# A change to a kernel

A Trainium2 kernel in raw Bass. Each change is traced through the code before it is run; then its result is given, and at the end why.

## The inputs

From the reference program:

~~~python
D_MODEL = 1024
BATCH = 1
SEQ = 256
DEPTH = 2
N_A_LAYERS = DEPTH // 2
N_B_LAYERS = DEPTH - N_A_LAYERS
LRU_WIDTH = 1280
LRU_BLOCK = 256
LRU_HEADS = LRU_WIDTH // LRU_BLOCK
CONV_WIDTH = 4
LRU_C = 8.0
N_HEADS = 8
N_KV_HEADS = 4
HEAD_DIM = 128
KV_GROUP = N_HEADS // N_KV_HEADS
MOBA_BLOCK = 256
MOBA_TOPK = 3
Q_CHUNK = 16
REL_BUCKETS = 32
REL_MAX_DIST = 128
D_FF = -(-8 * D_MODEL // (3 * 256)) * 256
RMS_EPS = 1e-6
NEG_INF = -1e30
PLE_DIM = 256
D_MIX = D_MODEL
MLA_HEADS = 8
MLA_NOPE = 64
MLA_ROPE = 32
MLA_V = 64
Q_LORA = 256
KV_LORA = 128
DIL_HEADS = 8
DIL_HEAD_DIM = 64
DIL_CONFIGS = ((128, 1), (512, 4), (2048, 16))
D_FF_2 = 2816
MACARON = 0.5
ROPE_THETA = 10000.0
EPS = 1e-6
Q_BLOCK = 128
NEG = -1e30
N_NORMS = 8
MLA_WIDTH = MLA_HEADS * MLA_V
DIL_WIDTH = DIL_HEADS * DIL_HEAD_DIM
N_IN = Q_LORA + KV_LORA + MLA_ROPE + 3 * DIL_WIDTH
_drawn_inputs = setup_inputs
def setup_inputs(seed=0):
    out = dict(first_inputs(seed))
    for name, value in second_inputs(seed + 1).items():
        if name != "x":
            out[name + "_2"] = value
    return out
def setup_inputs(seed=0):
    import zlib
    import numpy as np
    out = dict(_drawn_inputs(seed))
    spreads = {}
    factors = {'norm_mix': 8.0,
     'norm_ffn': 6.23,
     'lru_b_gates': 8.0,
     'kv_mod_b': 3.214,
     'kv_norm': 8.0,
     'rel_bias': 3.537,
     'q_norm_2': 8.0,
     'kv_norm_2': 4.403,
     'group_out_norm_2': 3.312}
    for name, (base, spread) in spreads.items():
        noise = np.random.default_rng([zlib.crc32(name.encode()), seed]).standard_normal(out[name].shape)
        drawn = base * np.exp(spread * noise) if base else spread * noise
        out[name] = __import__('jax').numpy.asarray(drawn.astype(out[name].dtype))
    for name, factor in factors.items():
        out[name] = (out[name] * factor).astype(out[name].dtype)
    return out
~~~

## The kernel

This version passes the check below. Parts that the changes do not touch are left out, as marked.

~~~python
import math
from contextlib import ExitStack
import numpy as np
import concourse.bass as bass
from concourse import mybir
F32 = mybir.dt.float32
F32R = mybir.dt.float32r
I32 = mybir.dt.int32
ALU = mybir.AluOpType
ACT = mybir.ActivationFunctionType
P = 128
S = 256
D = 1024
CH = D // P
# ... lines 15 to 17 left out
LCH = LRU // P
LHEADS = 5
HEADS = 8
# ... lines 21 to 47 left out
RING = 3
MOD_GROUPS = 7
MOD_RING = 2
G_MIX0, G_A0, G_B0, G_KV, G_MIX1, G_A1, G_B1 = range(MOD_GROUPS)
N_MIX0, N_FFN0, N_KV, N_FFN1, N_FIN = range(5)
L_PRE1, L_POST1, L_PREMIX, L_QLAT, L_KVLAT, L_GMLA, L_GDIL, L_POSTMIX, L_PRE2, L_POST2, L_PREPLE, L_POSTPLE = range(12)
# ... lines 54 to 56 left out
APPLY_CHUNKS = [CH] * 5 + [8, 8, 2, 1, 4, 4, 8, 8] * LAYERS2
def before(counts, n):
    return sum(counts[:n])
def norm2(l, k):
    return 5 + 12 * l + k
def apply2(l, k):
    return 5 + 8 * l + k
def norm_at(n):
    return {L_KVLAT: 2, L_GDIL: 4}.get((n - 5) % 12, 0) if n >= 5 else 0
def base2(l, k=0):
    return B_L2 + l * PER_L2 + k
# ... lines 68 to 74 stand in the diff
    COL_AT[_name] = _n
    _n += _k
NCOLS = _n
def build(nc, stream, mods, x_t, cols_d, onehot, rb_t, masks, pos, p_t, out_t):
    scratch = nc.dram_tensor("bias_rows", (HEADS, P, 512), F32, kind="Internal").ap()
    with ExitStack() as ctx:
        def sb(name, shape, dt=F32):
            return ctx.enter_context(nc.sbuf_tensor(name, shape, dt))
        def sem(name):
            return ctx.enter_context(nc.semaphore(name))
        bank = [ctx.enter_context(nc.psum_tensor(f"bank{i}", [P, 512], F32)) for i in range(8)]
# ... lines 86 to 106 left out
        shared = sb("shared", [P, 4 * 2048])
        mod_raw = shared[:, 0:4096].rearrange("p (r n) -> p r n", r=2)
        mod_acc = shared[:, 4096:8192].rearrange("p (r n) -> p r n", r=2)
        f = shared[:, 0:2048].rearrange("p (c s) -> p c s", c=CH)
# ... lines 111 to 121 stand in the diff
            v = work[:, at:at + n]
            if len(shape) == 2:
                v = v.rearrange("p (a b) -> p a b", a=shape[0])
            elif len(shape) == 3:
                v = v.rearrange("p (a b c) -> p a b c", a=shape[0], b=shape[1])
            return v
        y_br = area(0, LCH, S)
        xc = area(2560, LCH, S)
        r_g = area(5120, LCH, S)
        i_g = area(7680, LCH, S)
        rbb = area(5120, HEADS, P)
        bias_rows = area(6144, HEADS, 512)
        onehot_sb = area(10240, 512)
        gate_s = area(0, 2, 512)
        hid = area(1024, 2, 512)
        q_a = area(0, CH, S)
# ... lines 138 to 160 stand in the diff
        xp = sb("xp", [P, 2, 2, S + 3])
        rb_sb = sb("rb_sb", [32, HEADS])
        def col(name, k):
            return cols[:, COL_AT[name] + k:COL_AT[name] + k + 1]
        def modcol(g, k):
            return modc[:, 16 * g + k:16 * g + k + 1]
        s_cols, s_x, s_rb, s_oh = sem("cols_landed"), sem("x_landed"), sem("rb_landed"), sem("onehot_landed")
        landed = [sem(f"slab_landed{r}") for r in range(RING)]
        mod_landed = [sem(f"mod_landed{r}") for r in range(MOD_RING)]
        s_late = sem("late_landed")
        s_rows = sem("bias_rows_stored")
        s_bias = sem("bias_landed")
        s_out = sem("out_stored")
        hi_ready, lo_ready, slab_done = sem("hi_ready"), sem("lo_ready"), sem("slab_done")
        bank_done = sem("bank_done")
        sq_ready, stat_ready, var_ready, rs0_ready = sem("sq_ready"), sem("stat_ready"), sem("var_ready"), sem("rs0_ready")
        newton, rstd_ready = sem("newton"), sem("rstd_ready")
        nt_ready, nh_ready, nl_ready = sem("normed_ready"), sem("normed_hi_ready"), sem("normed_lo_ready")
        x_ready, f_ready, f_scaled = sem("x_ready"), sem("f_ready"), sem("f_scaled")
        silu_done, hid_done, hh_ready, hl_ready = sem("silu_done"), sem("hid_done"), sem("hid_hi_ready"), sem("hid_lo_ready")
        const_ready = sem("const_ready")
        ident0 = sem("ident_zeroed")
        rbb_ready = sem("rbb_ready")
        row_mm, row_ev = sem("bias_row_made"), sem("bias_row_copied")
        cs_ready = sem("cs_ready")
        mod_step, mod_red, modc_ready = sem("mod_step"), sem("mod_reduced"), sem("modc_ready")
        acc_zero = sem("acc_zero")
        scale_ready = sem("scale_ready")
        half_ready = sem("half_ready")
        lam_act, lam_dve = sem("lambda_act"), sem("lambda_dve")
        pad_zero = sem("pad_zero")
        xbr_ready, conv_step, conv_done, y_ready = sem("xbr_copied"), sem("conv_step"), sem("conv_done"), sem("gelu_ready")
        xch_ready, xcl_ready = sem("conv_hi_ready"), sem("conv_lo_ready")
        gate_done, gates_ready = sem("gates_made"), sem("gates_ready")
        bi_ready, decay_ready = sem("gated_input_ready"), sem("decay_ready")
        mult2_step, mult2_ready, mult_ready = sem("mult2_step"), sem("mult2_ready"), sem("mult_ready")
        scan_step, z_ready, zh_ready, zl_ready = sem("scan_step"), sem("z_ready"), sem("z_hi_ready"), sem("z_lo_ready")
# ... lines 198 to 203 stand in the diff
        pg_ready = sem("ple_gate_ready")
        block = ctx.enter_context(nc.Block())
        U_LRU, U_FFN0, U_MOBA, U_FFN1, U_FIN = range(5)
        def u2(l, k):
# ... lines 208 to 210 left out
        def _(sp):
# ... lines 212 to 215 left out
            with sp.Fori(1, SLABS // RING) as i:
                for r in range(RING):
                    src = stream[bass.ds(i * RING + r, 1)].rearrange("a p n -> p (a n)")
                    split = sp.snap(i * RING + (r - RING + 1))
                    sp.wait_ge(lo_ready, split)
                    sp.dma_start(raw[:, r, :], src).then_inc(landed[r], 16)
# ... lines 222 to 229 left out
        def _(pool):
# ... lines 231 to 239 left out
            with pool.Fori(1, 8 * MOD_GROUPS // MOD_RING) as i:
                for r in range(MOD_RING):
                    src = mods[bass.ds(i * MOD_RING + r, 1)].rearrange("a p n -> p (a n)")
                    used = pool.snap(i * MOD_RING + (r - MOD_RING + 1))
                    pool.wait_ge(mod_step, used)
                    pool.dma_start(mod_raw[:, r, :], src).then_inc(mod_landed[r], 16)
            pool.wait_ge(mod_red, MOD_GROUPS)
# ... lines 247 to 252 stand in the diff
                pe.matmul(out, w_h, v_h, start=start, stop=False, skip_group_check=True)
                pe.matmul(out, w_h, v_l, start=False, stop=False, skip_group_check=True)
                return pe.matmul(out, w_l, v_h, start=False, stop=stop, skip_group_check=True)
# ... lines 256 to 304 left out
            def ffn(i, b, ap):
                f0 = FJ * i
                def group(j, ready, slot, chunk_ready=None, j_par=None):
                    par = j_par
                    for k, out in enumerate((bank[par], bank[2 + par])):
# ... lines 310 to 312 left out
                        feature_slab(slot + k, out, chunk_ready if k == 0 else None).then_inc(slab_done, 1)
                def down(j, ready, slot, par, first=False, last=False):
                    pe.wait_ge(lo_ready, ready)
                    pe.wait_ge(hl_ready, j + (f0 + 1))
                    sums_slab(slot, hid_hi[:, par], hid_lo[:, par], first, last).then_inc(slab_done, 1)
# ... lines 318 to 328 left out
            def attention(heads, qk, pv, o0):
                n = len(heads)
                def score(k):
                    if k >= 2:
                        pe.wait_ge(sc_done, heads[k] - 1)
# ... lines 334 to 337 left out
                            mm = pe.matmul(out, lhs, rhs, start=(t == 0 and i == 0), stop=(i == len(parts) - 1), skip_group_check=True)
                    mm.then_inc(qk_done, 1)
                def turn(k):
# ... lines 341 to 347 stand in the diff
                def weigh(k):
                    pe.wait_ge(pt_done, heads[k] + 1)
# ... lines 350 to 356 stand in the diff
                    if 0 <= k < n:
                        turn(k)
                    if k >= 1:
# ... lines 360 to 371 left out
            for i in range(10):
                s = B_WIN + i
                need_slab(s)
                if i in (0, 1):
                    pe.wait_ge(row_ev, HEADS)
# ... lines 377 to 380 left out
                feature_slab(s, bank[i % 4], before(APPLY_CHUNKS, A_MIX0) if i == 0 else None).then_inc(slab_done, 1)
            for hd in range(LHEADS):
# ... lines 383 to 386 left out
                for k in range(2):
# ... lines 388 to 394 left out
                    mm.then_inc(slab_done if k == 1 and hd in GATE_ENDS else gate_done, 1)
# ... lines 396 to 398 left out
            for i in range(LHEADS):
                need_slab(B_LOUT + i)
                pe.wait_ge(zl_ready, i + 1)
                sums_slab(B_LOUT + i, a_hi[:, 2 * i:2 * i + 2], a_lo[:, 2 * i:2 * i + 2], i == 0, i == LHEADS - 1).then_inc(slab_done, 1)
# ... lines 403 to 407 left out
            for i in range(4):
# ... lines 409 to 415 left out
                mm.then_inc(slab_done, 1)
            for i in range(4):
                need_slab(B_Q + i)
                pe.wait_ge(qkv_act, i + 1)
                feature_slab(B_Q + i, bank[i], before(APPLY_CHUNKS, A_MIX1) if i == 0 else None).then_inc(slab_done, 1)
            pe.wait_ge(qkv_act, 8)
# ... lines 422 to 426 left out
            for i in range(4):
                need_slab(B_O + i)
                pe.wait_ge(o_done, 2 * i + 2 if i else HEADS)
                sums_slab(B_O + i, a_hi[:, 2 * i:2 * i + 2], a_lo[:, 2 * i:2 * i + 2], i == 0, i == 3).then_inc(slab_done, 1)
# ... lines 431 to 433 left out
            for l in range(LAYERS2):
# ... lines 435 to 439 left out
                d0, c0 = 8 * l, 8 + 8 * l
                for i in range(8):
                    need_slab(b + i)
                    if i in (4, 5, 6, 7):
                        pe.wait_ge(qkv_dve, d0 + i - 3)
# ... lines 445 to 448 left out
                    mm.then_inc(slab_done, 1)
# ... lines 450 to 455 left out
                pe.wait_ge(qkv_dve, d0 + 5)
                feature_slab(sC, bank[0], None, 1, P).then_inc(up_done, 1)
                at = before(APPLY_CHUNKS, apply2(l, LA_KVLAT))
                pe.wait_ge(nl_ready, at + 1)
                pe.wait_ge(qkv_dve, d0 + 6)
                lat_h, lat_l = hid_hi[:, 0, 0, :], hid_lo[:, 0, 0, :]
                for k in range(2):
                    if k == 1:
                        pe.wait_ge(qkv_act, c0 + 1)
# ... lines 465 to 468 left out
                for t in range(2):
                    wh, wl = weights(sC, 1024 + 512, 512)
                    tk = slice(t * P, (t + 1) * P)
# ... lines 472 to 474 left out
                mm.then_inc(slab_done, 1)
                need_slab(sQ)
                at = before(APPLY_CHUNKS, apply2(l, LA_QLAT))
                pe.wait_ge(nl_ready, at + 2)
                pe.wait_ge(qkv_act, c0 + 2)
                for k, out in enumerate((bank[3], bank[6], bank[7], bank[0])):
                    if k == 3:
                        pe.wait_ge(qkv_dve, d0 + 7)
# ... lines 483 to 488 left out
                mm.then_inc(slab_done, 1)
                pe.wait_ge(qkv_act, c0 + 8)
                pe.wait_ge(qkv_dve, d0 + 8)
                def qk(k, t):
# ... lines 493 to 503 stand in the diff
                    r = slice(64 * (h % 2), 64 * (h % 2) + 64)
                    gate = 8 + 8 * l + k // 2 - 1 if k >= 4 and k % 2 == 0 else None
                    return lambda kt: v[:, kt, h * 64:(h + 1) * 64], bank[4 + (k // 2) % 2][r, 0:256], gate
                attention([HEADS + 16 * l + k for k in range(16)], qk, pv, 0)
                norm_stat(norm2(l, L_GMLA), 0)
                norm_stat(norm2(l, L_GDIL), 1)
                for i in range(4):
                    need_slab(base2(l, M_OUT) + i)
                    pe.wait_ge(nl_ready, before(APPLY_CHUNKS, apply2(l, LA_GMLA)) + 2 * i + 2)
                    sums_slab(base2(l, M_OUT) + i, a_hi[:, 2 * i:2 * i + 2], a_lo[:, 2 * i:2 * i + 2], i == 0, i == 3).then_inc(slab_done, 1)
# ... lines 514 to 524 left out
                mm.then_inc(slab_done, 1)
                norm_stat(norm2(l, L_PREPLE), 1)
                for i in range(4):
# ... lines 528 to 530 left out
                    feature_slab(base2(l, M_PGATE) + i, bank[i], before(APPLY_CHUNKS, apply2(l, LA_PREPLE)) if i == 0 else None).then_inc(slab_done, 1)
                norm_stat(norm2(l, L_POSTPLE), 0)
        @block.scalar
        def _(act):
            made = [0]
            def split_to(n):
                for s in range(made[0], min(n, SLABS)):
                    act.wait_ge(landed[s % RING], 16 * (s // RING + 1))
                    if s >= RING:
                        act.wait_ge(slab_done, s - RING + 1)
                    act.copy(w_hi[:, s % RING, :], raw[:, s % RING, :]).then_inc(hi_ready, 1)
                made[0] = max(made[0], min(n, SLABS))
            def squares(n, src, ready):
                for c in range(NORM_CHUNKS[n]):
                    ready(c)
                    act.activation(sq[:, norm_at(n) + c, :], src(c), ACT.Square).then_inc(sq_ready, 1)
# ... lines 547 to 549 left out
            def normed_hi(ap, out, shift=None, free=None, at=0):
                if free is not None:
                    act.wait_ge(slab_done, free)
                for c in range(APPLY_CHUNKS[ap]):
                    act.wait_ge(nt_ready, before(APPLY_CHUNKS, ap) + c + 1)
                    if shift is None:
                        ins = act.copy(out(c), sq[:, at + c, :])
                    else:
                        ins = act.activation(out(c), sq[:, c, :], ACT.Identity, bias=shift(c))
                    ins.then_inc(nh_ready, 1)
# ... lines 560 to 619 left out
            for i in range(5):
# ... lines 621 to 626 left out
                sums = bank[i % 4]
                act.copy(xp[:, i % 2, :, 3:S + 3], sums[:, :].rearrange("p (c s) -> p c s", c=2))
                for m in range(2):
                    c = 2 * i + m
                    ins = act.activation(xc[:, c, :], sums[:, m * S:(m + 1) * S], ACT.Identity,
                                         scale=col("conv_w", 3 * LCH + c), bias=col("conv_b", c))
                ins.then_inc(xbr_ready, 1)
                split_to(s + 4)
            for i in range(5):
                s = B_WIN + 5 + i
                act.wait_ge(slab_done, s + 1)
# ... lines 638 to 640 left out
            act.wait_ge(slab_done, B_GATE)
            for hd in range(LHEADS):
                act.wait_ge(conv_done, hd + 1)
                act.copy(a_hi[:, 2 * hd:2 * hd + 2, :], xc[:, 2 * hd:2 * hd + 2, :]).then_inc(xch_ready, 1)
            act.wait_ge(s_rows, 16)
            for hd in range(LHEADS):
                for k, dst in enumerate((r_g, i_g)):
                    if k == 1 and hd in GATE_ENDS:
                        act.wait_ge(slab_done, B_GATE + hd // 2 + 1)
                    else:
                        act.wait_ge(gate_done, 2 * hd + k + 1 - sum(h < hd for h in GATE_ENDS))
                    for m in range(2):
                        c = 2 * hd + m
                        ins = act.activation(dst[:, c, :], bank[(2 * hd + k) % 4][:, m * S:(m + 1) * S], ACT.Sigmoid,
                                             bias=col("b_gates", k * LCH + c))
                    ins.then_inc(gates_ready, 1)
            act.wait_ge(lam_dve, LAM_STEPS)
            for hd in range(LHEADS):
                act.wait_ge(bi_ready, hd + 1)
                for c in (2 * hd, 2 * hd + 1):
                    act.activation(xc[:, c, :], r_g[:, c, :], ACT.Exp, scale=lam[:, 6, c:c + 1])
                    ins = act.activation(r_g[:, c, :], r_g[:, c, :], ACT.Tanh, scale=lam[:, 7, c:c + 1])
                ins.then_inc(decay_ready, 1)
# ... lines 664 to 667 left out
            for hd in range(LHEADS):
                act.wait_ge(z_ready, hd + 1)
                act.copy(a_hi[:, 2 * hd:2 * hd + 2, :], i_g[:, 2 * hd:2 * hd + 2, :]).then_inc(zh_ready, 1)
# ... lines 671 to 683 left out
            for i in range(4):
                act.wait_ge(slab_done, B_KV + i + 1)
                dst = k_a[:, 2 * i:2 * i + 2, :] if i < 2 else v_a[:, :, 256 * (i - 2):256 * (i - 1)]
                act.copy(dst, bank[i][:, :].rearrange("p (c s) -> p c s", c=2)).then_inc(qkv_act, 1)
# ... lines 688 to 690 left out
            for i in range(4):
                act.wait_ge(slab_done, B_Q + i + 1)
                act.activation(q_a[:, 2 * i:2 * i + 2, :], bank[i][:, :].rearrange("p (c s) -> p c s", c=2), ACT.Copy,
                               scale=P ** -0.5).then_inc(qkv_act, 1)
                split_to(B_Q + i + 4)
            def attention(heads, copy_out=None):
                n = len(heads)
                def exps(k):
                    h = heads[k]
# ... lines 700 to 706 stand in the diff
                    ins.then_inc(exp_done, 1)
                def turned(k):
                    h = heads[k]
# ... lines 710 to 716 stand in the diff
                    if k + 2 < n:
                        exps(k + 2)
                    if copy_out is not None and k >= 1:
                        copy_out(k - 1)
            def moba_out(h):
                act.wait_ge(pv_done, h + 1)
                act.copy(a_hi[:, h, :], bank[4 + h % 2][:, 0:256]).then_inc(oh_done, 1)
            attention(list(range(HEADS)), moba_out)
# ... lines 725 to 736 left out
            for l in range(LAYERS2):
# ... lines 738 to 740 left out
                if l == 0:
                    for k in range(4):
                        act.wait_ge(trig_step, TRIG_AT[k])
                        act.activation(rope[:, k, :], red[:, k % 2, :], ACT.Sin).then_inc(trig_act, 1)
# ... lines 745 to 748 left out
                x_norm(norm2(l, L_PREMIX), u2(l, 0))
                normed_hi(apply2(l, LA_PREMIX), a_out)
                split_to(b + 3)
                c0, d0 = 8 + 8 * l, 8 * l
# ... lines 753 to 762 stand in the diff
                rsqrt(norm2(l, L_KVLAT))
                normed_hi(apply2(l, LA_KVLAT), lambda c: hid_hi[:, 0, 0, :], at=2)
                act.wait_ge(slab_done, b + 8)
                act.copy(v_dil[:, :, 256:512], bank[3][:, :].rearrange("p (c s) -> p c s", c=2)).then_inc(qkv_act, 1)
                split_to(b + 11)
                for k in range(2):
                    act.wait_ge(up_done, UP2 * l + 2 + k)
                    act.copy(k_nope[:, 2 * k:2 * k + 2, :], bank[1 + k][:, :].rearrange("p (c s) -> p c s", c=2)).then_inc(qkv_act, 1)
                act.wait_ge(up_done, UP2 * l + 4)
                act.copy(v_mla[:, 0, :], bank[4][:, :]).then_inc(qkv_act, 1)
                act.wait_ge(slab_done, b + 9)
                act.copy(v_mla[:, 1, :], bank[5][:, :]).then_inc(qkv_act, 1)
# ... lines 775 to 782 stand in the diff
                o0 = 8 + 8 * l
                squares(norm2(l, L_GMLA), lambda c: f[:, c, :], lambda c: act.wait_ge(o_done, o0 + 8))
                squares(norm2(l, L_GDIL), lambda c: f[:, 4 + c, :], lambda c: None)
# ... lines 786 to 788 left out
                normed_hi(apply2(l, LA_GDIL), lambda c: a_hi[:, 4 + c, :], at=4)
# ... lines 790 to 796 left out
                act.wait_ge(slab_done, bf + 3 * FJ)
                act.copy(hid_hi[:, 1], ptok[:, l]).then_inc(ph_ready, 1)
# ... lines 799 to 803 left out
                for i in range(4):
                    act.wait_ge(slab_done, base2(l, M_PGATE) + i + 1)
# ... lines 806 to 811 left out
        def _(dve):
# ... lines 813 to 815 left out
            def split_to(n):
                for s in range(made[0], min(n, SLABS)):
                    dve.wait_ge(hi_ready, s + 1)
                    dve.tensor_tensor(w_lo[:, s % RING, :], raw[:, s % RING, :], w_hi[:, s % RING, :].bitcast(F32),
                                      ALU.subtract).then_inc(lo_ready, 1)
                made[0] = max(made[0], min(n, SLABS))
            def mod(g, kc):
# ... lines 823 to 825 left out
                if kc == 0:
                    if g >= 2:
                        dve.wait_ge(mod_red, g - 1)
                    ins = dve.tensor_scalar(acc, mod_raw[:, s % MOD_RING, :], cs[:, 0:1], None, ALU.mult)
                else:
                    dve.wait_ge(mod_step, s)
                    ins = dve.scalar_tensor_tensor(out=acc, in0=mod_raw[:, s % MOD_RING, :], scalar=cs[:, kc:kc + 1], in1=acc,
                                                   op0=ALU.mult, op1=ALU.add)
                ins.then_inc(mod_step, 1)
                steps[0] += 1
            def mod_columns(g, b):
                dve.wait_ge(mod_red, g + 1)
                at = COL_AT["mod_b"] + 16 * g
                dve.tensor_tensor(modc[:, 16 * g:16 * g + 16], bank[b][:, 0:16], cols[:, at:at + 16], ALU.add).then_inc(modc_ready, 1)
            def scale_of(k, g, at, gain):
                dve.wait_ge(modc_ready, g + 1)
                dve.scalar_tensor_tensor(out=scale1[:, CH * k:CH * k + CH], in0=modc[:, 16 * g + at:16 * g + at + CH], scalar=1.0,
                                         in1=cols[:, gain:gain + CH], op0=ALU.add, op1=ALU.mult).then_inc(scale_ready, 1)
            def root(n, b, features):
                dve.wait_ge(stat_ready, n + 1)
                dve.tensor_scalar(var[:, :], bank[b][:, 0:S], 1.0 / features, EPS, ALU.mult, ALU.add).then_inc(var_ready, 1)
                dve.wait_ge(rs0_ready, n + 1)
                dve.scalar_tensor_tensor(out=nwt[:, :], in0=rs0[:, :], scalar=-0.5, in1=rs0[:, :], op0=ALU.mult, op1=ALU.mult).then_inc(newton, 1)
# ... lines 849 to 853 left out
            def normed(ap, n, src, gain, hi, lo, shift=None, at=0):
                a0, m = before(APPLY_CHUNKS, ap), APPLY_CHUNKS[ap]
                def low(c):
                    dve.wait_ge(nh_ready, a0 + c + 1)
                    if shift is None:
                        ins = dve.tensor_tensor(lo(c), sq[:, at + c, :], hi(c).bitcast(F32), ALU.subtract)
                    else:
                        ins = dve.scalar_tensor_tensor(out=lo(c), in0=sq[:, at + c, :], scalar=shift(c), in1=hi(c).bitcast(F32),
# ... lines 862 to 961 left out
            at = COL_AT["lambda"]
# ... lines 963 to 967 left out
            for l in range(LAYERS2):
                for k in range(2):
                    at = COL_AT["gains2"] + 64 * l + CH * (1 + 4 * k)
# ... lines 971 to 977 left out
            for i in range(5):
                s = B_WIN + i
                dve.wait_ge(xbr_ready, i + 1)
                for k in range(3):
                    for m in range(2):
# ... lines 983 to 985 left out
                        ins = dve.scalar_tensor_tensor(out=xc[:, c, :], in0=xp[:, i % 2, m, k:k + S], scalar=col("conv_w", k * LCH + c),
# ... lines 987 to 994 left out
            for hd in range(LHEADS):
                dve.wait_ge(xch_ready, hd + 1)
                dve.tensor_tensor(a_lo[:, 2 * hd:2 * hd + 2, :], xc[:, 2 * hd:2 * hd + 2, :], a_hi[:, 2 * hd:2 * hd + 2, :].bitcast(F32),
                                  ALU.subtract).then_inc(xcl_ready, 1)
            for hd in range(LHEADS):
                h2 = slice(2 * hd, 2 * hd + 2)
                dve.wait_ge(gates_ready, 2 * hd + 2)
                dve.tensor_tensor(i_g[:, h2, :], i_g[:, h2, :], xc[:, h2, :], ALU.mult).then_inc(bi_ready, 1)
# ... lines 1003 to 1007 left out
            for hd in range(LHEADS):
                h2, tmp = slice(2 * hd, 2 * hd + 2), sq[:, 2 * (hd % 4):2 * (hd % 4) + 2, :]
                dve.wait_ge(decay_ready, hd + 1)
                dve.tensor_tensor(tmp, xc[:, h2, :], xc[:, h2, :], ALU.mult).then_inc(mult2_step, 1)
                dve.wait_ge(mult2_step, hd + 1)
                dve.scalar_tensor_tensor(out=r_g[:, h2, :], in0=tmp, scalar=1.0, in1=r_g[:, h2, :], op0=ALU.add, op1=ALU.mult).then_inc(mult2_ready, 1)
            def z_low(hd):
                h2 = slice(2 * hd, 2 * hd + 2)
                dve.wait_ge(zh_ready, hd + 1)
                dve.tensor_tensor(a_lo[:, h2, :], i_g[:, h2, :], a_hi[:, h2, :].bitcast(F32), ALU.subtract).then_inc(zl_ready, 1)
            for hd in range(LHEADS):
                h2 = slice(2 * hd, 2 * hd + 2)
                dve.wait_ge(mult_ready, hd + 1)
                dve.tensor_tensor(i_g[:, h2, :], i_g[:, h2, :], r_g[:, h2, :], ALU.mult).then_inc(scan_step, 1)
                dve.wait_ge(scan_step, 2 * hd + 1)
                for c in (2 * hd, 2 * hd + 1):
                    ins = dve.tensor_tensor_scan(r_g[:, c, :], xc[:, c, :], i_g[:, c, :], 0.0, ALU.mult, ALU.add)
                ins.then_inc(scan_step, 1)
                dve.wait_ge(scan_step, 2 * hd + 2)
                dve.tensor_tensor(i_g[:, h2, :], r_g[:, h2, :], y_br[:, h2, :], ALU.mult).then_inc(z_ready, 1)
# ... lines 1028 to 1055 left out
            def attention(heads, add, copy_out):
                n = len(heads)
                def scores(k):
                    h = heads[k]
# ... lines 1060 to 1073 stand in the diff
                    for t, (lo, hi) in enumerate(((0, P), (P, 384))):
                        ins = dve.tensor_scalar(pr[:, h % 2, lo:hi], pr[:, h % 2, lo:hi], rsum[:, h % 2, t:t + 1], None, ALU.mult)
                    ins.then_inc(pn_done, 1)
                for k in range(-3, n + 1):
# ... lines 1078 to 1083 left out
            def moba_out(h):
                dve.wait_ge(oh_done, h + 1)
                dve.tensor_tensor(a_lo[:, h, :], bank[4 + h % 2][:, 0:256], a_hi[:, h, :].bitcast(F32), ALU.subtract).then_inc(o_done, 1)
# ... lines 1087 to 1105 left out
            for c in range(CH):
                dve.scalar_tensor_tensor(out=x[:, c, :], in0=x[:, c, :], scalar=col("final_norm", c), in1=rstd[:, N_FIN % 2, :],
                                         op0=ALU.mult, op1=ALU.mult).then_inc(x_ready, 1)
# ... lines 1109 to 1112 left out
            def post(l, k, n, b, gain):
                root(n, b, D)
                p = 4 * l + k
                def add(c):
                    dve.wait_ge(f_scaled, CH * p + c + 1)
                    dve.tensor_tensor(x[:, c, :], x[:, c, :], f[:, c, :], ALU.add).then_inc(x_ready, 1)
                for c in range(CH):
                    dve.scalar_tensor_tensor(out=f[:, c, :], in0=f[:, c, :], scalar=gain(c), in1=rstd[:, n % 2, :],
                                             op0=ALU.mult, op1=ALU.mult).then_inc(f_scaled, 1)
# ... lines 1122 to 1126 left out
            def link(ins):
                trig[0] += 1
                ins.then_inc(trig_step, 1)
                dve.wait_ge(trig_step, trig[0])
            def rope_tables():
                dve.wait_ge(s_late, 48)
                link(dve.tensor_copy(pos_f, pos_i))
                for kind, inv in enumerate(("inv_mla", "inv_dil")):
                    link(dve.tensor_scalar(ang, pos_f, col(inv, 0), None, ALU.mult))
                    for k in range(2):
# ... lines 1137 to 1139 left out
                        link(dve.tensor_scalar(t, ang, 1.0 / TWO_PI, 0.25 if k == 0 else 0.0, ALU.mult, ALU.add))
                        link(dve.tensor_scalar(t, t, MAGIC, -MAGIC, ALU.add, ALU.add))
                        link(dve.scalar_tensor_tensor(out=r, in0=t, scalar=-C1, in1=ang, op0=ALU.mult, op1=ALU.add))
                        link(dve.scalar_tensor_tensor(out=r, in0=t, scalar=-C2, in1=r, op0=ALU.mult, op1=ALU.add))
                        link(dve.scalar_tensor_tensor(out=r, in0=t, scalar=-C3, in1=r, op0=ALU.mult, op1=ALU.add))
                        link(dve.tensor_scalar(r, r, math.pi / 2 if k == 0 else 0.0, PI_SAFE, ALU.add, ALU.min))
                        link(dve.tensor_scalar(r, r, -PI_SAFE, None, ALU.max))
# ... lines 1147 to 1152 stand in the diff
                ins.then_inc(rope_step, 1)
                return n_rope[0]
            def scaled(out, src, scale, table):
                return rlink(dve.scalar_tensor_tensor(out=out, in0=src, scalar=scale, in1=table, op0=ALU.mult, op1=ALU.mult))
            def place_free(taken):
# ... lines 1158 to 1174 stand in the diff
                split_to(base2(l) + 3)
                if l == 0:
                    rope_tables()
                ffn(2 + 2 * l, base2(l))
                b = base2(l, M_MIX)
                split_to(b + 2)
                take_sums(l, 0, 4 + 3 * l, b - 1)
                dve.wait_ge(half_ready, 2 * LAYERS2)
                post(l, 0, norm2(l, L_POST1), 0, lambda c: half_g[:, 16 * l + c:16 * l + c + 1])
                root(norm2(l, L_PREMIX), 1, D)
# ... lines 1185 to 1191 stand in the diff
                dve.wait_ge(slab_done, b + 2)
                scaled(kr, bank[1][:, S:2 * S], 1.0, rope[:, 0, :])
                dve.tensor_copy(kv_lat[:, 0, :], bank[1][:, 0:S]).then_inc(qkv_dve, 1)
# ... lines 1195 to 1201 stand in the diff
                       lambda c: a_hi[:, 8 + c, :], lambda c: a_lo[:, 8 + c, :])
                split_to(b + 10)
                root(norm2(l, L_KVLAT), 7, P)
                normed(apply2(l, LA_KVLAT), norm2(l, L_KVLAT), lambda c: kv_lat[:, c, :], lambda c: col("kv_norm2", l + c),
                       lambda c: hid_hi[:, 0, 0, :], lambda c: hid_lo[:, 0, 0, :], None, 2)
                split_to(b + 11)
                dve.wait_ge(up_done, UP2 * l + 1)
# ... lines 1209 to 1215 stand in the diff
                for m in range(2):
                    scaled(rt[:, m, :], bank[7][:, m * S:(m + 1) * S], 96 ** -0.5, rope[:, 0, :])
                for m in range(2):
                    n = scaled(rt[:, 2 + m, :], bank[0][:, m * S:(m + 1) * S], 96 ** -0.5, rope[:, 1, :])
                dve.wait_ge(rope_step, n)
                dve.tensor_tensor(q_rope[:, :, :], rt[:, 0:2, :], rt[:, 2:4, :], ALU.add).then_inc(qkv_dve, 1)
                split_to(b + 13)
                def pair_out(k):
                    if k % 2:
                        h = HEADS + 16 * l + k
                        dve.wait_ge(pv_done, h + 1)
                        dve.tensor_copy(f[:, (k // 2 + 4) % 8, :], bank[4 + (k // 2) % 2][:, 0:256]).then_inc(o_done, 1)
# ... lines 1228 to 1242 left out
                dve.tensor_tensor(hid_lo[:, 1], ptok[:, l], hid_hi[:, 1].bitcast(F32), ALU.subtract).then_inc(pl_ready, 1)
# ... lines 1244 to 1246 left out
                root(norm2(l, L_PREPLE), 1, D)
                normed(apply2(l, LA_PREPLE), norm2(l, L_PREPLE), x_src, gain2(l, 6), a_h, a_l)
                split_to(bf + 3 * FJ + 4)
                for i in range(4):
                    dve.wait_ge(pg_ready, 4 * l + i + 1)
                    dve.tensor_tensor(f[:, 2 * i:2 * i + 2, :].rearrange("p c s -> p (c s)"), bank[4 + i][:, :], gate_s[:, i % 2, :],
                                      ALU.mult).then_inc(f_ready, 1)
# ... lines 1254 to 1260 stand in the diff
TRIG_AT = [9, 16, 24, 31]
UP2 = 6
def conv_count(i, k, m):
    return 5 * i + 2 * k + m + 1
def wide(w):
    return w.reshape(-1, P, w.shape[1]).transpose(1, 0, 2).reshape(P, -1)
def stream_slabs(a):
    win = a["lru_w_in"][0]
    for at in (LRU, 0):
# ... lines 1270 to 1276 left out
    for w in (a["w_kv"], a["attn_w_q"][0]):
        for i in range(4):
            yield wide(w[:, 256 * i:256 * (i + 1)])
    yield from tall(a["attn_w_o"][0])
    yield from ffn_slabs(a["ffn_w_gate"][1], a["ffn_w_up"][1], a["ffn_w_down"][1])
    for l in range(LAYERS2):
        yield from ffn_slabs(a["ffn_gate_2"][l, 0], a["ffn_up_2"][l, 0], a["ffn_down_2"][l, 0])
        w = a["w_in_2"][l]
        kr, rot = w[:, 384:416], np.concatenate([w[:, 400:416], w[:, 384:400]], axis=1)
# ... lines 1286 to 1294 stand in the diff
        yield np.concatenate([wide(np.concatenate([rot] * 4, axis=1)), up], axis=1)
        q = a["w_q_up_2"][l].reshape(256, HEADS, 96)
        slots = [4 * c + next(h for h in range(4) if rope_slot(h) == s) for c in range(2) for s in range(4)]
        pairs = q[:, slots, 64:]
        turned = np.concatenate([pairs[:, :, 16:], pairs[:, :, :16]], axis=2)
        yield wide(np.concatenate([q[:, :, :64].reshape(256, 512), pairs.reshape(256, 256), turned.reshape(256, 256)], axis=1))
        yield from tall(a["w_out_2"][l])
        yield from ffn_slabs(a["ffn_gate_2"][l, 1], a["ffn_up_2"][l, 1], a["ffn_down_2"][l, 1])
# ... lines 1303 to 1320 left out
    for pair in ([0], [1], [2], [3, 4], [5], [6]):
# ... lines 1322 to 1324 left out
def columns(a):
    def cut(v):
        return v.reshape(-1, P).T
    inv_m = (10000.0 ** (-np.arange(0, 32, 2, dtype=np.float32) / np.float32(32))).astype(np.float32)
    inv_d = (10000.0 ** (-np.arange(0, 64, 2, dtype=np.float32) / np.float32(64))).astype(np.float32)
    parts = {
        "c": cut(a["c"]), "norm_mix": cut(a["norm_mix"]), "norm_ffn": cut(a["norm_ffn"]), "kv_norm": cut(a["kv_norm"]),
        "final_norm": cut(a["final_norm"]), "gains2": cut(a["norm_gains_2"]), "q_norm2": cut(a["q_norm_2"]),
        "kv_norm2": cut(a["kv_norm_2"]), "group2": cut(a["group_out_norm_2"]), "conv_w": cut(a["lru_conv_w"]),
        "conv_b": cut(a["lru_conv_b"]), "b_gates": cut(a["lru_b_gates"]), "lambda": cut(a["lru_lambda"]),
# ... lines 1335 to 1340 stand in the diff
    return np.ascontiguousarray(np.concatenate([parts[n] for n, _ in COLS], axis=1))
def bucket(dist):
    if dist < 16:
        return dist
    return min(16 + int(math.log(dist / 16) / math.log(8) * 16 + 1e-9), 31)
def shape_constants():
    onehot = np.zeros((33, 512), np.float32)
# ... lines 1348 to 1390 left out
~~~

## The check

Each version is built for the chip and then run in the instruction-level simulator with its race detector on. The run must end, and the outputs must be finite and agree with the reference within bounds. A version can fail by a data race, a semaphore race, a deadlock, NaN or inf, wrong values, a read of memory that it has not written, or a refusal by the build. The simulator fills memory that was never written with NaN and refuses most reads of bytes that still belong to an earlier tile. The race detector takes semaphore waits and drains, with what follows from them, as order. Queue order serves between TensorE's matmuls and transposes, except in the row-tile case below; on another engine it does not order a compute instruction's write after an earlier compute instruction's read, whatever the distance. It also counts as data races, when nothing orders them, two engines on one PSUM bank and 32-partition quadrant, reads included; two matmuls from different row tiles of one tiling mode into one bank and quadrant; and two Pool instructions in which different Q7 cores both read or both write the same 16 partitions, the cores being counted from each operand's start partition. A wait on an engine's compute instruction covers its earlier compute instructions. Most reads of SBUF or PSUM bytes last written under another tensor's name are refused, padding included.

## Change 1, to the kernel above

~~~diff
--- before.py
+++ after.py
@@ -68,7 +68,7 @@
 COLS = [("c", CH), ("norm_mix", 2 * CH), ("norm_ffn", 2 * CH), ("kv_norm", CH), ("final_norm", CH),
         ("gains2", LAYERS2 * 8 * CH), ("q_norm2", LAYERS2 * 2), ("kv_norm2", LAYERS2), ("group2", LAYERS2 * CH),
         ("conv_w", 4 * LCH), ("conv_b", LCH), ("b_gates", 2 * LCH), ("lambda", LCH), ("mod_b", MOD_GROUPS * 16),
-        ("inv_mla", 1), ("inv_dil", 1), ("sign_mla", 1)]
+        ("inv_mla", 1), ("inv_dil", 1), ("sign_mla", 1), ("sign_dil", 1)]
 COL_AT = {}
 _n = 0
 for _name, _k in COLS:
@@ -111,11 +111,8 @@
         rope = shared[:, 2048:3072].rearrange("p (k s) -> p k s", k=4)
         mask = shared[:, 3072:3840].rearrange("p (k s) -> p k s", k=2)
         ptok = shared[:, 3840:4864].rearrange("p (l c s) -> p l c s", l=2, c=2)
-        pos_i = shared[:, 4864:5120].bitcast(I32)
-        pos_f = shared[:, 5120:5376]
-        ang = shared[:, 5376:5632]
-        turn = shared[:, 5632:6144].rearrange("p (k s) -> p k s", k=2)
-        red = shared[:, 6144:6656].rearrange("p (k s) -> p k s", k=2)
+        kr_m = shared[:, 4864:5888].rearrange("p (h s) -> p h s", h=4)
+        q_dil = shared[:, 6144:8192].rearrange("p (h s) -> p h s", h=HEADS)
         work = sb("work", [P, 10752])
         def area(at, *shape):
             n = int(np.prod(shape))
@@ -138,23 +135,25 @@
         k_a = area(2048, KVH, S)
         v_a = area(3072, 2, 512)
         bias = area(7168, HEADS, 384)
-        q_dil = area(0, 4, S)
-        k_dil = area(1024, 4, S)
+        k_dil = area(0, 4, S)
+        k_nope = area(1024, 4, S)
         v_dil = area(2048, 2, 512)
-        q_nope = area(3072, 4, S)
-        q_rope = area(4096, 2, S)
-        k_nope = area(4608, 4, S)
-        v_mla = area(5632, 2, 512)
-        q_lat = area(8960, 2, S)
-        kv_lat = area(9472, 1, S)
-        kr = area(9728, S)
+        v_mla = area(3072, 2, 512)
+        q_lat = area(6400, 2, S)
+        kv_lat = area(6912, 1, S)
+        kr = area(7168, S)
+        q_nope = area(7424, HEADS, S)
+        q_rope = area(9472, 2, S)
+        swap = area(9984, 512)
         sc = area(4096, 2, 384)
         prob = area(4864, 2, 384)
         prob_t = area(5632, 2, 384)
-        sc2 = area(6656, 2, 384)
-        prob2 = area(7424, 2, 384)
-        prob_t2 = area(8192, 2, 384)
-        rt = area(6656, 4, S)
+        rt = area(4096, 4, S)
+        pos_i = area(4096, S).bitcast(I32)
+        pos_f = area(4352, S)
+        ang = area(4608, S)
+        turn = area(4864, 2, S)
+        red = area(5376, 2, S)
         nmax = sb("nmax", [P, 2, 2])
         ssum = sb("ssum", [P, 2, 2])
         rsum = sb("rsum", [P, 2, 2])
@@ -198,6 +197,7 @@
         qkv_act, qkv_dve, rope_step = sem("qkv_copied_act"), sem("qkv_copied_dve"), sem("rope_step")
         qk_done, sc_done, exp_done, rs_done, pn_done = sem("qk_done"), sem("scores_done"), sem("exp_done"), sem("rsum_done"), sem("probs_done")
         tr_done, pt_done, pv_done, o_done, oh_done = sem("probs_turned"), sem("probs_t_done"), sem("pv_done"), sem("o_done"), sem("o_hi_done")
+        rows_zero, swap_ready = sem("rows_zeroed"), sem("halves_exchanged")
         up_done = sem("latent_up_done")
         trig_step, trig_act, rope_ready = sem("trig_step"), sem("trig_act"), sem("rope_ready")
         ph_ready, pl_ready = sem("p_hi_ready"), sem("p_lo_ready")
@@ -247,6 +247,9 @@
             pool.dma_start(mask, masks.rearrange("k p s -> p k s")).then_inc(s_late, 16)
             pool.dma_start(pos_i, pos).then_inc(s_late, 16)
             pool.dma_start(ptok, p_t.rearrange("l (c p) s -> p l c s", p=P)).then_inc(s_late, 16)
+            pool.wait_ge(o_done, HEADS)
+            for zeroed in (kr_m, q_dil, q_nope):
+                nc.gpsimd.memset(zeroed, 0.0).then_inc(rows_zero, 1)
         @block.tensor
         def _(pe):
             def product(out, w_h, w_l, v_h, v_l, start, stop):
@@ -341,7 +344,7 @@
                     pe.wait_ge(pn_done, heads[k] + 1)
                     if k >= 2:
                         pe.wait_ge(pt_done, heads[k] - 1)
-                    pr = (prob if heads[k] < HEADS else prob2)[:, heads[k] % 2]
+                    pr = prob[:, heads[k] % 2]
                     for t in range(3):
                         mm = pe.transpose(bank[2 + k % 2][:, t * P:(t + 1) * P], pr[:, t * P:(t + 1) * P], ident[:, :])
                     mm.then_inc(tr_done, 1)
@@ -350,7 +353,7 @@
                     lhs, out, gate = pv(k)
                     if gate is not None:
                         pe.wait_ge(o_done, gate)
-                    pt = (prob_t if heads[k] < HEADS else prob_t2)[:, heads[k] % 2]
+                    pt = prob_t[:, heads[k] % 2]
                     pe.matmul(out[:, 0:256], lhs(0), pt[:, 0:256], start=True, stop=False, skip_group_check=True)
                     pe.matmul(out[:, 128:256], lhs(1), pt[:, 256:384], start=False, stop=True, skip_group_check=True).then_inc(pv_done, 1)
                 for k in range(-3, n + 1):
@@ -493,11 +496,8 @@
                     tk, keys = slice(t * P, (t + 1) * P), slice(0, P * (t + 1))
                     h = k % HEADS
                     if k < HEADS:
-                        r, g = slice(32 * (h % 4), 32 * (h % 4) + 32), 2 * (h // 4)
-                        return [(q_dil[r, g + i, tk], k_dil[r, g + i, keys]) for i in range(2)]
-                    r = slice(64 * (h % 2), 64 * (h % 2) + 64)
-                    at = 32 * rope_slot(h)
-                    return [(q_nope[r, h // 2, tk], k_nope[r, h // 2, keys]), (q_rope[at:at + 32, h // 4, tk], kr[at:at + 32, keys])]
+                        return [(q_dil[:, h, tk], k_dil[:, h // 2, keys])]
+                    return [(q_nope[:, h, tk], k_nope[:, h // 2, keys]), (q_rope[:, h // 4, tk], kr_m[:, rope_slot(h), keys])]
                 def pv(k):
                     h = k % HEADS
                     v = v_dil if k < HEADS else v_mla
@@ -700,7 +700,7 @@
                     act.wait_ge(sc_done, h + 1)
                     if k >= 2:
                         act.wait_ge(tr_done, h - 1)
-                    src, dst = (sc, prob) if h < HEADS else (sc2, prob2)
+                    src, dst = sc, prob
                     for t, (lo, hi) in enumerate(((0, P), (P, 384))):
                         ins = act.activation(dst[:, h % 2, lo:hi], src[:, h % 2, lo:hi], ACT.Exp, scale=-1.0,
                                              bias=nmax[:, h % 2, t:t + 1], accum_out=ssum[:, h % 2, t:t + 1])
@@ -710,7 +710,7 @@
                     act.wait_ge(tr_done, h + 1)
                     if k >= 2:
                         act.wait_ge(pv_done, h - 1)
-                    act.copy((prob_t if h < HEADS else prob_t2)[:, h % 2, :], bank[2 + k % 2][:, 0:384]).then_inc(pt_done, 1)
+                    act.copy(prob_t[:, h % 2, :], bank[2 + k % 2][:, 0:384]).then_inc(pt_done, 1)
                 for k in range(-2, n + 1):
                     if 0 <= k < n:
                         turned(k)
@@ -753,10 +753,18 @@
                 split_to(b + 4)
                 squares(norm2(l, L_QLAT), lambda c: q_lat[:, c, :], lambda c: act.wait_ge(qkv_dve, d0 + 1))
                 split_to(b + 5)
-                split_to(b + 9)
+                squares(norm2(l, L_KVLAT), lambda c: kv_lat[:, c, :], lambda c: act.wait_ge(qkv_dve, d0 + 2))
+                for i in range(4):
+                    act.wait_ge(slab_done, b + 3 + i)
+                    if i:
+                        act.wait_ge(qkv_dve, d0 + 2 + i)
+                    for q in range(4):
+                        ins = act.copy(swap[32 * (q ^ 1):32 * (q ^ 1) + 32, :], bank[(2 + i) % 4][32 * q:32 * q + 32, :])
+                    ins.then_inc(swap_ready, 1)
+                    split_to(b + 6 + i)
                 rsqrt(norm2(l, L_QLAT))
                 normed_hi(apply2(l, LA_QLAT), lambda c: a_hi[:, 8 + c, :])
-                squares(norm2(l, L_KVLAT), lambda c: kv_lat[:, c, :], lambda c: act.wait_ge(qkv_dve, d0 + 2))
+                act.wait_ge(rows_zero, 3)
                 act.wait_ge(slab_done, b + 7)
                 act.copy(v_dil[:, :, 0:256], bank[2][:, :].rearrange("p (c s) -> p c s", c=2)).then_inc(qkv_act, 1)
                 split_to(b + 10)
@@ -775,8 +783,10 @@
                 split_to(b + 12)
                 for k, src in enumerate((bank[3], bank[6])):
                     act.wait_ge(up_done, UP2 * l + 5 + k)
-                    act.activation(q_nope[:, 2 * k:2 * k + 2, :], src[:, :].rearrange("p (c s) -> p c s", c=2), ACT.Copy,
-                                   scale=96 ** -0.5).then_inc(qkv_act, 1)
+                    for m in range(2):
+                        ins = act.activation(q_nope[64 * m:64 * m + 64, 4 * k + m:4 * k + 4:2, :],
+                                             src[64 * m:64 * m + 64, :].rearrange("p (c s) -> p c s", c=2), ACT.Copy, scale=96 ** -0.5)
+                    ins.then_inc(qkv_act, 1)
                 act.wait_ge(slab_done, b + 10)
                 split_to(b + 13)
                 attention([HEADS + 16 * l + k for k in range(16)])
@@ -1060,14 +1070,14 @@
                     dve.wait_ge(qk_done, h + 1)
                     if k >= 2:
                         dve.wait_ge(exp_done, h - 1)
-                    dst = sc if h < HEADS else sc2
+                    dst = sc
                     for t, (lo, hi) in enumerate(((0, P), (P, 384))):
                         ins = dve.tensor_tensor_reduce(dst[:, h % 2, lo:hi], bank[k % 2][:, lo:hi], add(k)[:, lo:hi], -1.0, 3.0e38,
                                                        ALU.add, ALU.min, nmax[:, h % 2, t:t + 1])
                     ins.then_inc(sc_done, 1)
                 def normalise(k):
                     h = heads[k]
-                    pr = prob if h < HEADS else prob2
+                    pr = prob
                     dve.wait_ge(exp_done, h + 1)
                     dve.reciprocal(rsum[:, h % 2, :], ssum[:, h % 2, :]).then_inc(rs_done, 1)
                     dve.wait_ge(rs_done, h + 1)
@@ -1147,6 +1157,7 @@
                         assert trig[0] == TRIG_AT[2 * kind + k]
                 dve.wait_ge(trig_act, 4)
                 dve.tensor_scalar(rope[:, 1, :], rope[:, 1, :], col("sign_mla", 0), None, ALU.mult).then_inc(rope_ready, 1)
+                dve.tensor_scalar(rope[:, 3, :], rope[:, 3, :], col("sign_dil", 0), None, ALU.mult).then_inc(rope_ready, 1)
             n_rope = [0]
             def rlink(ins):
                 n_rope[0] += 1
@@ -1158,17 +1169,21 @@
                 if n_rope[0]:
                     dve.wait_ge(rope_step, n_rope[0])
                     dve.wait_ge(qkv_dve, taken)
-            def rope_dilated(dst, g, sums, scale, taken):
-                va, vb = sums[:, 0:S], sums[:, S:2 * S]
+            def rope_dilated(dst, g, sums, scale, taken, swaps):
+                pair = lambda v: v.rearrange("p (c s) -> p c s", c=2)
+                both = lambda k: rope[:, k:k + 1, :].to_broadcast([P, 2, S])
                 place_free(taken)
-                scaled(rt[:, 0, :], va, scale, rope[:, 2, :])
-                scaled(rt[:, 1, :], vb, scale, rope[:, 3, :])
-                n = scaled(rt[:, 2, :], vb, scale, rope[:, 2, :])
-                n = scaled(rt[:, 3, :], va, scale, rope[:, 3, :])
-                dve.wait_ge(rope_step, n - 2)
-                rlink(dve.tensor_tensor(dst[:, 2 * g, :], rt[:, 0, :], rt[:, 1, :], ALU.subtract))
+                dve.wait_ge(swap_ready, swaps)
+                scaled(rt[:, 0:2, :], pair(sums[:, :]), scale, both(2))
+                n = scaled(rt[:, 2:4, :], pair(swap), scale, both(3))
                 dve.wait_ge(rope_step, n)
-                dve.tensor_tensor(dst[:, 2 * g + 1, :], rt[:, 2, :], rt[:, 3, :], ALU.add).then_inc(qkv_dve, 1)
+                if dst is k_dil:
+                    dve.tensor_tensor(dst[:, 2 * g:2 * g + 2, :], rt[:, 0:2, :], rt[:, 2:4, :], ALU.add).then_inc(qkv_dve, 1)
+                    return
+                for m in range(2):
+                    r = slice(64 * m, 64 * m + 64)
+                    ins = dve.tensor_tensor(dst[r, 4 * g + m:4 * g + 4:2, :], rt[r, 0:2, :], rt[r, 2:4, :], ALU.add)
+                ins.then_inc(qkv_dve, 1)
             for l in range(LAYERS2):
                 root(norm2(l, L_PRE1), 1, D)
                 normed(apply2(l, LA_PRE1), norm2(l, L_PRE1), x_src, gain2(l, 0), a_h, a_l)
@@ -1185,7 +1200,8 @@
                 normed(apply2(l, LA_PREMIX), norm2(l, L_PREMIX), x_src, gain2(l, 2), a_h, a_l)
                 split_to(b + 3)
                 d0 = 8 * l
-                dve.wait_ge(rope_ready, 1)
+                dve.wait_ge(rope_ready, 2)
+                dve.wait_ge(rows_zero, 3)
                 dve.wait_ge(slab_done, b + 1)
                 dve.tensor_copy(q_lat[:, :, :].rearrange("p c s -> p (c s)"), bank[0][:, :]).then_inc(qkv_dve, 1)
                 split_to(b + 4)
@@ -1195,7 +1211,7 @@
                 split_to(b + 5)
                 for i in range(4):
                     dve.wait_ge(slab_done, b + 3 + i)
-                    rope_dilated(q_dil if i < 2 else k_dil, i % 2, bank[(2 + i) % 4], 64 ** -0.5 if i < 2 else 1.0, d0 + 2 + i)
+                    rope_dilated(q_dil if i < 2 else k_dil, i % 2, bank[(2 + i) % 4], 64 ** -0.5 if i < 2 else 1.0, d0 + 2 + i, 4 * l + i + 1)
                     split_to(b + 6 + i)
                 root(norm2(l, L_QLAT), 6, 256)
                 normed(apply2(l, LA_QLAT), norm2(l, L_QLAT), lambda c: q_lat[:, c, :], lambda c: col("q_norm2", 2 * l + c),
@@ -1209,7 +1225,10 @@
                 place_free(d0 + 6)
                 n = scaled(rt[:, 0, :], bank[0][:, 0:S], 1.0, rope[:, 1, :])
                 dve.wait_ge(rope_step, n)
-                dve.tensor_tensor(kr, kr, rt[:, 0, :], ALU.add).then_inc(qkv_dve, 1)
+                for h in range(4):
+                    r = slice(32 * h, 32 * h + 32)
+                    ins = dve.tensor_tensor(kr_m[r, h, :], kr[r, :], rt[r, 0, :], ALU.add)
+                ins.then_inc(qkv_dve, 1)
                 split_to(b + 12)
                 dve.wait_ge(slab_done, b + 10)
                 place_free(d0 + 7)
@@ -1254,7 +1273,7 @@
                     split_to(base2(l, M_PGATE) + i + 4)
                 post(l, 3, norm2(l, L_POSTPLE), 0, gain2(l, 7))
 def rope_slot(h):
-    return h % 4 // 2 + 2 * (h % 2)
+    return h % 4
 GATE_ENDS = (1, 3, 4)
 ATANH_LAST = 17
 LAM_STEPS = 5 + (ATANH_LAST - 3) // 2 + 5
@@ -1286,9 +1305,8 @@
         yield wide(w[:, 0:256])
         yield wide(np.concatenate([w[:, 256:384]] + [kr] * 4, axis=1))
         for part in range(2):
-            v = w[:, 416 + 512 * part:416 + 512 * (part + 1)].reshape(D, 2, 4, 2, 32)
             for g in range(2):
-                yield wide(v[:, g].transpose(0, 2, 1, 3).reshape(D, 256))
+                yield wide(w[:, 416 + 512 * part + 256 * g:416 + 512 * part + 256 * (g + 1)])
         for i in range(2):
             yield wide(w[:, 1440 + 256 * i:1440 + 256 * (i + 1)])
         up = a["w_kv_up_2"][l].reshape(P, HEADS, 2, 64).transpose(0, 2, 1, 3).reshape(P, 1024)
@@ -1335,6 +1353,7 @@
         "mod_b": np.concatenate([cut(a["mod_b"][0]), cut(a["kv_mod_b"]), cut(a["mod_b"][1])], axis=1),
         "inv_mla": np.tile(inv_m, 8)[:, None], "inv_dil": np.tile(inv_d, 4)[:, None],
         "sign_mla": np.tile(np.repeat(np.array([-1.0, 1.0], np.float32), 16), 4)[:, None],
+        "sign_dil": np.tile(np.repeat(np.array([-1.0, 1.0], np.float32), 32), 2)[:, None],
     }
     for n, k in COLS:
         assert parts[n].shape == (P, k), (n, parts[n].shape, k)
~~~

### Trace

1. The hunks, in order.
- COLS gains `sign_dil`, one column; the last hunk supplies its [128,1] data.
- `shared`: `kr_m` takes 4864:5888 and `q_dil` takes 6144:8192. `pos_i`, `pos_f`, `ang`, `turn` and `red` leave it.
- `work`: k_dil 0:1024, k_nope 1024:2048, v_dil 2048:3072, v_mla 3072:4096, rt 4096:5120, q_lat 6400:6912, kv_lat 6912:7168, kr 7168:7424, q_nope 7424:9472, q_rope 9472:9984, swap 9984:10496. The position buffers become pos_i 4096:4352, pos_f 4352:4608, ang 4608:4864, turn 4864:5376, red 5376:5888.
- sc2, prob2 and prob_t2 are removed from PE, ACT and DVE.
- New semaphores `rows_zero` and `swap_ready`; Pool memsets three buffers.
- PE scores become full-height products.
- ACT: exchange copies into `swap`, KVLAT squares moved earlier, `q_nope` written in halves.
- DVE: sign on rope[:,3], new `rope_dilated`, `kr_m` written by quadrants.
- `rope_slot` and the weight order change.

2. Column data. `sign_dil` repeats -1 and +1 over 32 rows each, tiled twice: 128 rows. The shape assertion holds, and `col("sign_dil", 0)` reads the column loaded with the others. Closed.

3. Does the dilated arithmetic survive? With plain weight order a chunk holds heads 2c and 2c+1 at rows 0:64 and 64:128, each split 32/32. The copy from `bank[...][32*q...]` to `swap[32*(q^1)...]` exchanges the halves. Row 0 gets v0 cos - v32 sin and row 32 gets v32 cos + v0 sin. For m=1, g=1, `4*g+m:4*g+4:2` is heads 5 and 7, from chunks 2 and 3. `k_dil[:, h // 2]` matches, and zero rows of `q_dil` remove the other head. Right.

4. Is the MLA form consistent? Head 6: `q_nope[0:64, 6]` comes from k=1, m=0, heads 4 and 6. `rope_slot(6)` is 2, `q_rope[:, 1]` has head 6 in rows 64:96, and `kr_m[:, 2]` is nonzero only there. The host `slots` become 0..7 with the same function. Both products use full rows, so no row-tile pair arises here. Closed.

5. Can `swap` or the banks race? ACT at i=0 waits `slab_done` b+3, copies four quadrants and the last copy increments `swap_ready`. DVE waits 4l+1 before reading either the bank or swap. At i=1 ACT waits `qkv_dve` d0+3, which DVE's i=0 final add gives (d0+1 q_lat, d0+2 kv_lat, d0+3 this one). At i=3 it waits d0+5. For l=1 the first value is 5, after four from l=0. Therefore ACT and DVE never read one bank together, and swap is free when rewritten.

6. Does the moved ACT work deadlock? KVLAT squares wait d0+2, which follows `slab_done` b+2 and needs no slab beyond b+3. ACT has split through b+4 by then. At i=0 `slab_done` b+3 needs slab b+2. `split_to(b + 6)` makes slab b+5 and its own wait is b+3. At i=3 it makes slab b+8, whose landing needs `lo_ready` b+6, given by DVE after its i=0 turn. Each trip advances. The squares use sq index 2, clear of QLAT's 0 and 1. No cycle is visible.

7. Are the zeroed rows protected? Pool passes `mod_red` 7 before overwriting the accumulators, and `o_done` 8 before overwriting `q_nope`, whose bytes lie inside MoBA `bias` 7168:10240. DVE and ACT wait `rows_zero` 3 before their writes. Pool to SBUF memset is legal. Later layers write only the same row blocks. Closed.

8. Do rt, sc and prob overlap safely in phase two? rt 4096:5120 lies over sc and part of prob. PE waits `qkv_dve` d0+8, given by the add that last reads rt. DVE writes sc only after `qk_done`, and ACT writes prob after `sc_done`. That ordering covers the same-engine reuse too.

9. Who owns `pos_i` between its load and its read? The load is `pool.dma_start(pos_i, pos).then_inc(s_late, 16)`, standing above the new `pool.wait_ge(o_done, HEADS)`. Its only printed gate is `pool.wait_ge(mod_red, MOD_GROUPS)`. Its reader is `rope_tables`, after `dve.wait_ge(s_late, 48)`, in the second-stack loop. Before this change those bytes were private `shared` columns 4864:5120 once modulation ended. Now they are work 4096:4352.

10. Other users of work 4096:4352: LRU `xc` 2560:5120 contains it, and MoBA `sc = area(4096, 2, 384)` has slot 0 at 4096:4480. For heads 0, 2, 4 and 6, DVE writes `dst[:, h % 2, lo:hi]` there and ACT reads it through Exp. `scores` waits `qk_done` and `exp_done`; neither implies `s_late`. So the DMA write and the DVE write of sc are unordered unless `mod_red` 7 itself can only arrive after MoBA.

11. Can `mod_red` 7 be that late? The calls of `mod` and the seventh reduction are in omitted lines. Group G_B1 belongs to the second gated layer, whose feed-forward directly follows MoBA's output, so its modulation is needed about then. Nothing printed ties it behind the attention. The added `o_done` wait before zeroing `q_nope`, over bias, indicates that the preceding wait does not establish the end of attention. The pos DMA does not receive that protection.

12. Consequence if the load is issued before attention: sc and the DMA write the same bytes without order, and even an early landing is overwritten by scores before `tensor_copy(pos_f, pos_i)`, giving wrong angles. The Trainium skill's DMA page says that only the full completion semaphore shows landed data; `s_late` is first seen waited long after sc. A race is met before the wrong outputs are compared.

13. Remaining temporaries: pos_f, ang, turn and red are first written by DVE after MoBA; ACT's Sin reads of red are joined by `trig_act` 4. They close.

14. Forecast: rotation, exchange and zero masking hold. The weak place is `pos_i` in bytes that MoBA scores use, with its DMA gated by modulation alone. The likely first failure is a data race between that DMA and the sc accesses; doubt remains only over the omitted place of the seventh reduction.

Verdict before the run: it fails with a data race (chance of passing: 14 in 100).

### Result

The version passed the check.

## Why change 1 passed

A near version failed with a data race:

~~~text
PsumBankConflict: PSUM bank conflict (core 0): DVE READ(bank2) and the earlier Activation READ(bank2) both use PSUM bank 2, partitions 0-31, and nothing orders them: the earlier instruction is Activation instruction #465 and engine DVE is only synchronized with Activation instructions through #463.
Prior Instruction I-10217 : ACT TensorCopy wait:S[slab_done]>=132 out=[dt.float32@work_set+354048:[[10752, 32], [1, 512]]] in=[dt.float32@bank2_set:[[512, 32], [1, 512]]] 
[cut]
~~~

From that version to this one:

~~~diff
--- before.py
+++ after.py
@@ -1174,6 +1174,6 @@
                 both = lambda k: rope[:, k:k + 1, :].to_broadcast([P, 2, S])
                 place_free(taken)
+                dve.wait_ge(swap_ready, swaps)
                 scaled(rt[:, 0:2, :], pair(sums[:, :]), scale, both(2))
-                dve.wait_ge(swap_ready, swaps)
                 n = scaled(rt[:, 2:4, :], pair(swap), scale, both(3))
                 dve.wait_ge(rope_step, n)
~~~

The easiest place to break is the half exchange, where ACT and DVE both read the same PSUM bank. ACT copies `bank[(2 + i) % 4]` by quadrants into `swap` and puts `swap_ready` on the fourth copy. In `rope_dilated`, `dve.wait_ge(swap_ready, swaps)` stands before the first `scaled`, which reads `sums`, that same bank. The count `4 * l + i + 1` matches one increment per trip.

The near version placed the wait between the two `scaled` calls, so it protected `swap` but not the bank. Its message names ACT #465 reading bank 2, partitions 0-31, against a DVE read, with DVE synchronized only through #463. The output offset confirms the copy: 354048 = 32 × 10752 + 9984, which is `swap` at partition 32, so q = 0 and i = 0. The deciding rule, that reads on one bank and quadrant must be ordered, comes from the check and the message; the PSUM page states it for the chip too.

In the other direction, ACT waits `qkv_dve` at `d0 + 2 + i` before refilling `swap`.

The pass also means the detector found `pos_i` ordered against MoBA's `sc`. The likely carrier is `mod_red` reaching 7 after the last `sc` use; no printed line shows it.

The trace in hindsight. Step 11 went wrong. It read the new wait as a sign: "the preceding wait does not establish the end of attention". `pool.wait_ge(o_done, HEADS)` guards `q_nope`, whose bytes lie in MoBA's `bias`, and asks for the last output. It says nothing about whether `sc` is still in use when `mod_red` reaches 7. The last read of `sc` is the Exp of head 7, before that head's turn, product and copy-out, so the two questions differ.

The printed code showed this distinction, and step 11 itself noted that nothing printed placed the seventh reduction on either side. Step 14 still turned the missing proof into a likely race. Step 12's wrong angles rested on the same unproved early issue, and the run did not bear them out.

Step 5 was right: it named the bank hazard and the wait that the near version moved. The wait counts in step 6 recount correctly.

To carry over. When a second engine starts reading a PSUM bank to build a rearranged copy, check that the wait on that copy stands before the first engine's own read of the bank, not merely before its read of the copy. A wait added for one buffer is no evidence that another buffer's earlier gate is too weak.
